# A change to a kernel

A Trainium2 kernel in raw Bass. Each change is traced through the code before it is run; then its result is given, and at the end why.

## The inputs

From the reference program:

~~~python
D_MODEL = 2048
BATCH = 1
SEQ = 256
DEPTH = 1
DEC_BATCH = 8
DEC_SEQ = 8
PAST_LEN = 2048
PAGE_SIZE = 128
MIX_WIDTH = D_MODEL // 2
RWKV_HEAD_DIM = 64
RWKV_HEADS = MIX_WIDTH // RWKV_HEAD_DIM
DECAY_RANK = 64
AAA_RANK = 64
GATE_RANK = 128
SGU_CHUNK = 128
SGU_GROUPS = 8
SGU_GROUP_DIM = MIX_WIDTH // SGU_GROUPS
XATTN_HEADS = 4
XATTN_HEAD_DIM = MIX_WIDTH // XATTN_HEADS
MEM_LEN = 256
N_BRANCH = 3
D_FF = 11 * D_MODEL // 4
CONV_WIDTH = 3
RMS_EPS = 1e-6
LN_EPS = 1e-5
GN_EPS = 64e-5
N_SHIFT = 3 * MIX_WIDTH + DECAY_RANK + AAA_RANK + GATE_RANK
N_IN = N_SHIFT + 2 * MIX_WIDTH + MIX_WIDTH + N_BRANCH * D_MODEL
kernel_name = 'rwkv7_sgu_memxattn_gated_hybrid_step'
_drawn_inputs = setup_inputs
def setup_inputs(seed: int = 0) -> dict:
    key = jax.random.key(seed)
    ks = iter(jax.random.split(key, 48))
    f32 = jnp.float32
    L, D, W, F2 = DEPTH, D_MODEL, MIX_WIDTH, 2 * D_FF
    nrm = lambda shape, s: jax.random.normal(next(ks), shape, f32) * s
    gain = lambda shape: 1.0 + nrm(shape, 0.05)
    return {
        'x_prompt': nrm((BATCH, SEQ, D), 1.0),
        'x_sample': nrm((DEC_BATCH, DEC_SEQ, D), 1.0),
        'mem_prompt': nrm((BATCH, MEM_LEN, D), 1.0),
        'state_wkv': nrm((L, DEC_BATCH, RWKV_HEADS, RWKV_HEAD_DIM, RWKV_HEAD_DIM), 0.3),
        'state_shift': nrm((L, DEC_BATCH, N_SHIFT), 1.0),
        'cache_mem_k': nrm((L, DEC_BATCH, MEM_LEN, XATTN_HEADS, XATTN_HEAD_DIM), 1.0),
        'cache_mem_v': nrm((L, DEC_BATCH, MEM_LEN, XATTN_HEADS, XATTN_HEAD_DIM), 1.0),
        'state_ffn_conv': nrm((L, DEC_BATCH, CONV_WIDTH - 1, F2), 1.0),
        'g_pre_mix': gain((L, D)),
        'w_in': nrm((L, D, N_IN), D ** -0.5),
        'mu_shift': jax.random.uniform(next(ks), (L, N_SHIFT), f32),
        'w0': jax.random.uniform(next(ks), (L, W), f32, -5.0, -0.5),
        'w_decay': nrm((L, DECAY_RANK, W), DECAY_RANK ** -0.5),
        'a0': nrm((L, W), 0.5),
        'w_aaa': nrm((L, AAA_RANK, W), AAA_RANK ** -0.5),
        'w_gate': nrm((L, GATE_RANK, W), GATE_RANK ** -0.5),
        'k_k': 0.85 + nrm((L, W), 0.05),
        'k_a': gain((L, W)),
        'r_k': nrm((L, RWKV_HEADS, RWKV_HEAD_DIM), 0.1),
        'lnx_w': gain((L, W)),
        'lnx_b': nrm((L, W), 0.02),
        'sgu_g': gain((L, W)),
        'sgu_b': nrm((L, W), 0.02),
        'w_s': nrm((L, SGU_GROUPS, SGU_CHUNK, SGU_CHUNK), SGU_CHUNK ** -0.5),
        'b_s': 1.0 + nrm((L, SGU_GROUPS, SGU_CHUNK), 0.1),
        'g_mem': gain((L, D)),
        'w_mem_k': nrm((L, D, W), D ** -0.5),
        'w_mem_v': nrm((L, D, W), D ** -0.5),
        'w_branch': nrm((L, N_BRANCH, W, D), W ** -0.5),
        'w_out': nrm((L, D, D), D ** -0.5),
        'g_post_mix': gain((L, D)),
        'g_pre_ffn': gain((L, D)),
        'w_up': nrm((L, D, F2), D ** -0.5),
        'conv_w': nrm((L, CONV_WIDTH, F2), CONV_WIDTH ** -0.5),
        'conv_b': nrm((L, F2), 0.02),
        'w_down': nrm((L, D_FF, D), D_FF ** -0.5),
        'g_post_ffn': gain((L, D)),
    }
def setup_inputs(seed=0):
    import zlib
    import numpy as np
    out = dict(_drawn_inputs(seed))
    spreads = {}
    factors = {'lnx_b': 6.371, 'sgu_b': 2.835, 'conv_b': 3.433}
    for name, (base, spread) in spreads.items():
        noise = np.random.default_rng([zlib.crc32(name.encode()), seed]).standard_normal(out[name].shape)
        drawn = base * np.exp(spread * noise) if base else spread * noise
        out[name] = __import__('jax').numpy.asarray(drawn.astype(out[name].dtype))
    for name, factor in factors.items():
        out[name] = (out[name] * factor).astype(out[name].dtype)
    return out
~~~

## The kernel

This version passes the check below. Parts that the changes do not touch are left out, as marked.

~~~python
from contextlib import ExitStack, contextmanager
import concourse.bass as bass
from concourse import mybir
F32 = mybir.dt.float32
F32R = mybir.dt.float32r
ALU = mybir.AluOpType
ACT = mybir.ActivationFunctionType
AX_X = mybir.AxisListType.X
ds = bass.ds
P = 128
D = 2048
KD = D // P
TP, NB, TB = 256, 8, 8
TS = NB * TB
T = TP + TS
W = D // 2
KW = W // P
# ... lines 18 to 24 left out
XT_ = T + 24
# ... lines 26 to 37 left out
U_BR = [66, 90, 114]
# ... lines 39 to 48 left out
for _name, _n in PARAMS:
# ... lines 50 to 52 left out
class Prog:
# ... lines 54 to 59 left out
    def do(self, ins, name=None):
        name = name or self.own
        ins.then_inc(self.sem(name), 1)
        self.n[name] = self.n.get(name, 0) + 1
        self.eng.wait_ge(self.sem(name), self.value(name))
    @contextmanager
    def loop(self, start, end, per):
        with self.eng.Fori(start, end) as i:
            first = {m: self.n.get(m, 0) for m in per}
# ... lines 69 to 71 left out
            before = dict(self.n)
# ... lines 73 to 78 left out
def hybrid_step(nc, A, O):
    ctx = ExitStack()
    with ctx:
        sems = {}
        def S(name):
            if name not in sems:
                sems[name] = ctx.enter_context(nc.semaphore(name))
            return sems[name]
# ... lines 87 to 98 left out
        qr = sb("q", [P, KW * XT_])
# ... lines 100 to 105 left out
        blk = sb("head_ones", [P, P])
# ... lines 107 to 140 left out
        def lin(c, k, i):
            return c if not k else k * i + c
        def load_unit(sp, src, c, k=0, i=0):
            if c >= 2 or k:
                count = lin(c - 1, k, i)
# ... lines 146 to 149 left out
                sp.wait_ge(S("lo_done"), count)
            sp.dma_start(raw[c % 2][:, :].rearrange("p (k n) -> p k n", n=src.shape[2]), src)\
              .then_inc(S(f"raw_loaded{c % 2}"), 16)
        def pe_left(eng, c, k, i, parts_k):
            if c >= NS or k:
                eng.wait_ge(S("parts"), lin(parts_of(c - NS), parts_k, i))
        def hi_unit(act, c, k=0, i=0, pk=None):
            if c >= U_END:
                return
# ... lines 159 to 170 stand in the diff
        def bank_free(pe, t, k=0, i=0):
            if t >= 4:
                pe.wait_ge(S(f"tile_out{t % 4}"), lin(t // 4, k // 4, i))
        def three(pe, out, a_hi, a_lo, b_hi, b_lo, first, last):
            pe.matmul(out, a_hi, b_hi, start=first, stop=False)
            pe.matmul(out, a_hi, b_lo, start=False, stop=False)
            return pe.matmul(out, a_lo, b_hi, start=False, stop=last)
        def pe_group_steps(pe, u, t, xh, xl, units, uk=0, tk=0, i=0, chunks=None):
            for h in range(units):
                pe.wait_ge(S("hi_done"), lin(u + h + 1, uk, i))
                s = (u + h) % NS
                for c in range(2):
# ... lines 183 to 193 left out
                    if c == 0:
                        pe.wait_ge(S("lo_done"), lin(u + h + 1, uk, i))
# ... lines 196 to 205 left out
        def tile_ready(eng, u, pk=0, i=0, part=2):
            eng.wait_ge(S("parts"), lin(parts_of(u) if part == 2 else parts_of(u) - 2 + part, pk, i))
        def kv(w, k0, n0, nk=8, nn=256):
            return w.rearrange("(kt p) n -> p kt n", p=P)[:, k0:k0 + nk, ds(n0, nn) if not isinstance(n0, int) else slice(n0, n0 + nn)]
        x_tok = [wk[:, 896:896 + D], wk[:, 896 + D:896 + 2 * D], qr[0:TS, 0:D]]
        x_turn = x_tok[0:2] + [qr[:, 0:D]]
# ... lines 212 to 387 left out
        def mem_pe(pe):
            for u in range(16):
# ... lines 390 to 400 left out
                for tt in range(2):
# ... lines 402 to 417 left out
                    if tt == 0:
                        pe.wait_ge(S("lo_done"), u + 1)
# ... lines 420 to 505 left out
        def mem_pool(pool):
            for t in range(8):
                pool.wait_ge(S(f"tile_out{t % 4}"), t // 4 + 1)
                g, tt = t // 2, t % 2
                dst = O["mem_k"] if g < 2 else O["mem_v"]
# ... lines 511 to 533 left out
        AT_STEP, _n = {}, 0
# ... lines 535 to 539 left out
        class Beside:
            def __init__(self, lag, unit, group):
                self.n, self.lag, self.unit, self.group = 0, lag, unit, group
            def due(self, step):
                while self.n < UNITS_W and 8 * (self.n + 1) + self.lag <= step:
                    self.unit(self.n)
                    if self.n % 2:
                        self.group(self.n // 2)
                    self.n += 1
            def before(self, name):
                self.due(AT_STEP[name])
        def beside_act(act):
            def unit(n):
                hi_unit(act, U_W + n + 2)
            def group(g):
                for c in range(2):
                    b = (T_W + 2 * g + c) % 4
                    tile_ready(act, U_W + 2 * g + 1, part=c + 1)
                    if g < 4:
                        act.activation(q[:, 2 * g + c, 0:T], bank[b][:, 0:T], ACT.Copy).then_inc(S(f"tile_out{b}"), 1)
# ... lines 560 to 565 left out
                    act.activation(last_t.rearrange("p (s k) -> p s k", s=NB + 1)[:, :, k],
                                   bank[b][:, TP - 1:T].rearrange("p (s t) -> p s t", t=1)[:, 0:65:8, 0], ACT.Copy)\
                       .then_inc(S("rw_part"), 1)
            return Beside(1, unit, group)
        def beside_dve(dve):
            def unit(n):
                lo_unit(dve, U_W + n + 2)
# ... lines 573 to 586 left out
        wa_in, sg = qr[:, 0:T], qr[:, T:2 * T]
        s0t = qr[:, 896:1408].rearrange("p (b v) -> p b v", b=NB)
        alm = qr[:, 1408:1920].rearrange("p (b t) -> p b t", b=NB)
        st_all = qr[:, 1920:2176]
# ... lines 591 to 595 left out
        v_, alp, be, ka, rh, t_x, t_ad, t_bd, t_bo, t_rt, t_bk, ka_t, t_ck, bon = [wslot(n) for n in range(2, 16)]
        v_t, t_a2, t_b2, alp_t = v_, t_x, be, t_bo
# ... lines 598 to 603 left out
        kkv, av = rw[:, 24, 0:T], rw[:, 25, 0:T]
        sq = qr[:, 2316:2636]
        wlr = qr[:, 640:896]
        pend_p, pend_s = qr[:, 2176:2180], qr[:, 2180:2188]
        sp_out = qr[0:64, 2188:2316]
        s_out = zz[0:64, 640:1664]
# ... lines 610 to 617 stand in the diff
        OUT, OUT_A = {}, {}
# ... lines 619 to 628 stand in the diff
            pool.wait_ge(S("shift_stage"), 2)
            pool.dma_start(O["shift_p"], sh_stage[0:KSH, 0:128]).then_inc(S("shift_stored"), 16)
            pool.dma_start(O["shift_s"][0:102, :], sh_stage[KSH:128, 0:128]).then_inc(S("shift_stored"), 16)
            pool.dma_start(O["shift_s"][102:208, :], sh_stage[0:106, 128:256]).then_inc(S("shift_stored"), 16)
        def wkv_pool(pool, pp):
            def load_low(j):
                n = slice(128 * j, 128 * j + 128)
                pool.dma_start(wlr[0:64, 0:128], A["w_decay"][:, n]).then_inc(S("pair_in"), 16)
                pool.dma_start(wlr[64:128, 0:128], A["w_aaa"][:, n]).then_inc(S("pair_in"), 16)
            def load_state(j):
                for h in range(2):
                    dst = s0raw.rearrange("v (b h k) -> v b h k", b=NB, h=2)[:, :, h, :]
                    pool.dma_start(dst, A["state_wkv"][:, 2 * j + h].rearrange("b v k -> v b k")).then_inc(S("pair_in"), 16)
            def load_gate(j):
                pool.dma_start(wlr[:, 128:256], A["w_gate"][:, 128 * j:128 * j + 128]).then_inc(S("gate_in"), 16)
# ... lines 644 to 650 left out
            for j in range(KW):
                pool.wait_ge(S("wkv_ps"), PS0 + NPR * j + PR["bonus"] + 1)
                load_low(min(j + 1, KW - 1))
                pool.wait_ge(S("wkv_ps"), PS0 + NPR * j + PR["s0t"] + 1)
                load_state(min(j + 1, KW - 1))
# ... lines 656 to 663 stand in the diff
                    src = s_out.rearrange("v (b h k) -> v b h k", b=NB, h=2)[:, :, h, :]
                    pool.dma_start(O["wkv_s"][:, 2 * j + h].rearrange("b v k -> v b k"), src).then_inc(S("state_stored"), 16)
                pool.dma_start(O["wkv_p"][2 * j:2 * j + 2].rearrange("h v k -> v h k"),
                               sp_out.rearrange("v (h k) -> v h k", h=2)).then_inc(S("state_stored"), 16)
                if j + 1 < KW:
                    pool.wait_ge(S("wkv_ps"), PS0 + NPR * (j + 1))
                    load_gate(j + 1)
                if j == 3:
                    pool.wait_ge(S("parts"), parts_of(U_BR[1] - 1))
                    for n, dst in enumerate((bh, bl)):
                        pool.dma_start(dst[:, :, :].rearrange("p k t -> p (k t)"), A["sgu_parts"][n]).then_inc(S("sgu_back"), 16)
        def row_(tile):
            return rw[:, slice(tile, tile + 1) if isinstance(tile, int) else ds(tile, 1), 0:T].rearrange("p k t -> p (k t)")
        def prepare_kk(dve, vv, j):
            vv.do(dve.tensor_scalar(kkv, row_(j + 8), pcol("k_k", j), None, ALU.mult))
            vv.do(dve.tensor_tensor(sq, kkv, kkv, ALU.mult), "kk_sq")
        def prepare_logs(dve, vv, j):
# ... lines 681 to 697 stand in the diff
            vv.do(dve.scalar_tensor_tensor(out=alp, in0=kkv, scalar=-1.0, in1=ldx, op0=ALU.mult, op1=ALU.mult))
            vv.do(dve.tensor_copy(alm_own, alp[:, TP:T].rearrange("p (b t) -> p b t", b=NB)))
        def prepare_ops(dve, vv, j):
            vv.do(dve.tensor_tensor(ka, row_(j + 8), cum, ALU.mult))
            vv.do(dve.tensor_tensor(be, av, cum, ALU.mult))
            vv.do(dve.tensor_tensor(rh, row_(j), pt, ALU.mult), "ops_ready")
        def prepare_rest(dve, vv, j):
            vv.do(dve.scalar_tensor_tensor(out=rk, in0=row_(j), scalar=pcol("r_k", j), in1=row_(j + 8), op0=ALU.mult,
                                           op1=ALU.mult), "rk_ready")
            vv.do(dve.tensor_copy(pend_p, pt[:, 0:TP].rearrange("p (c t) -> p c t", c=NCK)[:, :, CH - 1]))
            vv.do(dve.tensor_copy(pend_s, pt[:, TP:T].rearrange("p (b t) -> p b t", b=NB)[:, :, TB - 1]))
        alm_own = qr[:, 1408:1408 + 72 * NB].rearrange("p (b t) -> p b t", b=NB)[:, :, 0:TB]
        def wkv_start_dve(dve, vv, beside):
# ... lines 711 to 713 left out
            prepare_kk(dve, vv, 0)
            vv.do(dve.memset(alm, 0.0))
            vv.do(dve.memset(st_[0], 0.0), "ring_out")
            vv.do(dve.memset(st_[1], 0.0), "gated_out")
# ... lines 718 to 735 stand in the diff
            dve.wait_ge(S("mix_zero"), 1)
        STEPS = {"bonus": 8, "A2": 3, "RT1": 3, "RT2": 3, "Q": 3, "XB": 3, "alT": 4, "Z3": 4, "S1": 3, "S2": 3, "S3": 3,
                 "g": 5, "mean": 2, "var": 1}
        HELD = {"alT": 4, "g": 3}
        STEPS = {PR[_n]: v for _n, v in STEPS.items()}
        assert sum(STEPS.values()) == 48, sum(STEPS.values())
        UNIT_END = [next(p for p in range(NPR) if sum(STEPS.get(x, 0) for x in range(p + 1)) >= 8 * (j + 1)) for j in range(6)]
        def wkv_dve(dve, vv, n):
# ... lines 744 to 750 stand in the diff
                    dve.wait_ge(S("wkv_ps"), PS0 + NPR * i + PR[name] + 1)
                def tt(o, a, b, op, sem=None):
                    vv.do(dve.tensor_tensor(o, a, b, op), sem)
                def plain(o, name, n=T):
                    ps(name)
                    vv.do(dve.tensor_copy(o[:, 0:n], pbank(name)[:, 0:n]), "ring_out")
                def plus(o, name, n=T):
                    ps(name)
                    tt(o[:, 0:n], o[:, 0:n], pbank(name)[:, 0:n], ALU.add, "ring_out")
                def c3(ap):
                    return ap.rearrange("p (c t) -> p c t", t=CH)
                def part(o, name, at, chunks, m, sem=None):
                    k = len(chunks)
                    m = m[:, chunks[0]:chunks[0] + k, :] if len(m.shape) == 3 else bmid(m[:, :], k)
                    tt(c5(o)[:, chunks[0]:chunks[0] + k], c3(pbank(name)[:, at:at + 64 * k]), m, ALU.mult, sem)
                for name, cs in (("ABt", TURNED), ("ABs", UPRIGHT)):
                    k, states = 64 * len(cs), tuple(c for c in cs if c < NCK)
                    ps(name)
                    part(t_ad, name, 0, cs, m_ad)
                    part(t_bd, name, k, cs, m_bd)
                    part(t_bo, name, k, states, m_bo, "ring_out")
                for name, cs in (("beCt", TURNED), ("beCs", UPRIGHT)):
                    k = 64 * len(cs)
                    ps(name)
                    vv.do(dve.tensor_copy(zc3[:, cs[0]:cs[-1] + 1, 0:64], c3(pbank(name)[:, 0:k])))
                    tt(zc3[:, cs[0]:cs[-1] + 1, 64:128], c3(pbank(name)[:, k:2 * k]), m_in[:, cs[0]:cs[-1] + 1, :], ALU.mult, "ring_out")
                tt(c5(t_rt), c5(t_ad), bmid(m_id[:, :], NC), ALU.add)
                plain(t_a2, "A2")
                plain(t_b2, "B2")
                for name, cs in (("BCt", TURNED), ("BCs", UPRIGHT)):
                    ps(name)
                    part(t_bk, name, 0, cs, m_st)
                    part(t_ck, name, 64 * len(cs), cs, m_in, "ring_out")
# ... lines 784 to 793 stand in the diff
                ps("Z0s")
                vv.do(dve.tensor_copy(zc[:, 512:640], pbank("Z0s")[:, 0:128]), "ring_out")
                weights_low(1)
                plain(t_ad, "Q2", TP)
# ... lines 798 to 819 stand in the diff
                def state(c):
                    ps(f"S{c}")
                    vv.do(dve.scalar_tensor_tensor(out=st_[c], in0=pbank(f"S{c}")[:, 0:64], scalar=pend_p[:, c:c + 1],
                                                   in1=st_[c], op0=ALU.mult, op1=ALU.add), "ring_out")
# ... lines 824 to 844 stand in the diff
                                               op0=ALU.add, op1=ALU.mult))
                ps("mean")
                vv.do(dve.scalar_tensor_tensor(out=ym, in0=pbank("mean")[:, 0:T], scalar=-1.0 / HD, in1=y_,
                                               op0=ALU.mult, op1=ALU.add), "ring_out")
                tt(ysq, ym, ym, ALU.mult, "ym_sq")
                ps("trp")
                dve.wait_ge(S("state_free"), i + 1)
                vv.do(dve.tensor_copy(sp_out, pbank("trp")[0:64, 0:128]), "ring_out")
                vv.do(dve.scalar_tensor_tensor(out=ym, in0=ym, scalar=pcol("lnx_w", i), in1=bank[6][:, 0:T],
                                               op0=ALU.mult, op1=ALU.mult))
# ... lines 855 to 865 stand in the diff
                 "sam_ready": 1, "y_out": 1, "ym_sq": 1, "gated_out": 1, "gate_free": 4}
        def shift_act(act, aa):
            act.wait_ge(S("last_ps"), 1)
            aa.do(act.activation(sh_stage[:, 0:128], bank[4][:, 0:128], ACT.Copy), "shift_stage")
            aa.do(act.activation(sh_stage[0:106, 128:256], bank[4][0:106, 128:256], ACT.Copy), "shift_stage")
        def prepare_act(act, aa, j, ps=None, beside=None):
            if beside:
                beside.before("wq")
            if ps:
                i = j - 1
# ... lines 876 to 889 stand in the diff
            aa.do(act.activation(ldx, pbank("z")[:, 0:T], ACT.Tanh, scale=0.5,
                                 bias=half_b[:, ds(j, 1) if ps else slice(0, 1)]), "low_out")
            if ps:
                ps("za")
            else:
# ... lines 895 to 911 stand in the diff
                ps("mean")
                act.wait_ge(S("ring_out"), OUT0 + N_OUT * j)
                aa.do(act.activation(ysq, ysq, ACT.Sqrt), "gn_sqrt")
                for m in range(2):
                    ps(f"tr{m}")
                    aa.do(act.activation(s_out[:, 512 * m:512 * m + 512], pbank(f"tr{m}")[0:64, :], ACT.Copy), "turned_out")
            else:
                aa.do(act.activation(v_, row_(j + 16), ACT.Copy), "turned_out")
            act.wait_ge(S("ops_ready"), j + 1)
            aa.do(act.activation(v_, row_(j + 16), ACT.Copy), "v_copied")
        def wkv_act(act, aa, n):
            with aa.loop(4 * n, 4 * n + 4, {"act": 2, "low_out": 2, "exps": 3, "kk_root": 1, "v_copied": 1, "gn_sqrt": 1, "turned_out": N_OUT_A}) as i:
                units = [0]
                def stream(p):
# ... lines 926 to 928 left out
                def ps(name):
                    stream(PR[name])
                    act.wait_ge(S("wkv_ps"), PS0 + NPR * i + PR[name] + 1)
                prepare_act(act, aa, i + 1, ps)
# ... lines 933 to 936 left out
        def wkv_start_pe(pe, steps):
# ... lines 938 to 942 left out
            pe.wait_ge(S("pair_in"), 64)
            for h, name in enumerate(("z", "za")):
                r = slice(64 * h, 64 * h + 64)
                pe.matmul(pbank(name)[:, 0:T], wlr[r, 0:128], wa_in[r, :], start=True, stop=True).then_inc(S("wkv_ps"), 1)
            products(STEPS_RW["wq"])
            pe.wait_ge(S("kk_sq"), 1)
            pe.matmul(pbank("ssq")[:, 0:T], blk[:, :], sq, start=True, stop=True).then_inc(S("wkv_ps"), 1)
            products(ALL_W)
            pe.wait_ge(S("low_out"), 2)
        def wkv_pe(pe, n):
            u, t = U_BR[n], T_BR[n]
            for i in range(4 * n, 4 * n + 4):
# ... lines 955 to 965 left out
                def wait(name, value):
                    pe.wait_ge(S(name), value)
                def begin(name, *needs, ahead=0):
                    p = PR[name]
                    assert p == done[0] + ahead, name
                    for _ in range(STEPS.get(p, 0) - HELD.get(name, 0)):
                        next(steps, None)
                    if p < 3:
                        wait("ring_out", OUT0 + N_OUT * i)
                        wait("turned_out", OUT0_A + N_OUT_A * i)
                    need = list(needs)
                    if p >= 3 and name not in ("g", "beCs"):
                        before = list(PR)[p - 3]
                        if before in ("g", "beCs"):
# ... lines 980 to 985 stand in the diff
                    if by_dve:
                        wait("ring_out", OUT0 + N_OUT * i + 1 + max(by_dve))
                    if by_act:
                        wait("turned_out", OUT0_A + N_OUT_A * i + 1 + max(by_act))
                    return pbank(name)
                def end(ins):
                    ins.then_inc(S("wkv_ps"), 1)
                    done[0] += 1
# ... lines 994 to 1000 left out
                def each(name, a, b, needs=(), n=NC):
                    o = begin(name, *needs)
# ... lines 1003 to 1017 left out
                def both(turned, upright, a1, b1, a2, b2):
                    t, s = begin(turned), begin(upright, ahead=1)
                    if turned == "ABt":
                        wait("ops_ready", i + 1)
# ... lines 1022 to 1039 left out
                def apply(name, factor, chunks, *needs):
                    o = begin(name, *needs)
                    for n, c in enumerate(chunks):
                        last = heads(o[:, 128 * n:128 * n + 128], [(ch(factor, c), zc[:, 128 * c:128 * c + 128])])
                    end(last)
# ... lines 1045 to 1050 stand in the diff
                each("B2", t_ad, t_bd)
                both("BCt", "BCs", ka, alp, ka, rh)
                each("RT1", t_b2, t_rt, ("B2",))
                each("B4", t_a2, t_b2)
                o_t, o = begin("vkt"), begin("vks", ahead=1)
                wait("v_copied", i + 1)
# ... lines 1057 to 1062 left out
                into_chunk(ch(o, 3), ch(ka, 2), m_id, 2)
                last_t = into_chunk(ch(o_t, 3), ch(ka, 1), m_id, 1)
# ... lines 1065 to 1070 stand in the diff
                    last = pe.transpose(o[:, 64 * b:64 * b + 64], s0raw[:, 128 * b:128 * b + 128], ident[64:128, 64:128])
                end(last)
                each("Q", t_rt, t_bo, ("RT2",), NCK)
                each("QT", t_bo, t_rt, (), NCK)
                apply("Z0", t_rt, range(NCK))
                apply("Z0s", t_rt, range(NCK, NC))
                each("Q2", t_b2, t_a2, ("QT",), NCK)
                each("QT2", t_a2, t_b2, (), NCK)
                each("XB", t_bk, v_t)
                apply("Z1", t_b2, range(NCK), "Z0s")
                each("QT4", t_ad, t_bd, ("QT2",), NCK)
                o = begin("alT")
                into_chunk(ch(o, 1), ch(alp, 2), m_id, 2)
                into_chunk(ch(o, 2), ch(alp, 3), m_id, 3).then_inc(S("al_upright"), 1)
                for _ in range(HELD["alT"]):
                    next(steps, None)
# ... lines 1087 to 1100 stand in the diff
                o_t, o = begin("St", "Z3"), begin("Ss", ahead=1)
                wait("turned_out", OUT0_A + N_OUT_A * i + 1 + OUT_A["alT"])
# ... lines 1103 to 1106 left out
                def from_al(o, c):
                    return out_of_chunk(o, ch(alp_t, c - 1), zb(c), c)
# ... lines 1109 to 1119 left out
                def state(c):
                    o = begin(f"S{c}", f"S{c - 1}" if c > 1 else "St", *(["Ss"] if c == 2 else []))
                    end(heads(o[:, 0:64], [(ch(step_, c - 1), st_[c - 1])]))
                state(1)
                o = begin("X1")
# ... lines 1125 to 1129 left out
                o = begin("S4", "X1")
                wait("sam_ready", i + 1)
                wait("gated_out", i + 1)
# ... lines 1133 to 1140 left out
                o = begin("X", "S2")
# ... lines 1142 to 1146 left out
                wait("ring_out", OUT0 + N_OUT * i + 1 + OUT["X"])
# ... lines 1148 to 1157 left out
                wait("y_out", i + 1)
                wait("gate_in", 16 * i + 16)
# ... lines 1160 to 1170 left out
                wait("ym_sq", i + 1)
# ... lines 1172 to 1298 left out
            def end(ins):
                ins.then_inc(S("sgu_ps"), 1)
# ... lines 1301 to 1356 left out
        def attn_pool(pool):
            def load(b, dst, cache, mem, sem):
                src = A[cache][b].rearrange("(m p) h d -> p m (h d)", p=P) if b < NB else O[mem].rearrange("(m p) c -> p m c", p=P)
                pool.dma_start(dst, src).then_inc(S(sem), 16)
# ... lines 1361 to 1468 left out
            def end(ins):
                ins.then_inc(S("at_ps"), 1)
# ... lines 1471 to 1580 left out
        def branch_act_unit(act, j, i):
            hi_unit(act, U_BR[0] + j + 2, 6, i)
            if j % 3 == 1:
                for c in range(2):
                    t = T_BR[0] + 4 * (j // 3) + c
                    tile_ready(act, U_BR[0] + j, 12, i, c + 1)
                    act.wait_ge(S("gate_free"), 4 * i + 2 * (j // 3) + c + 1)
                    act.activation(gs[:, c, :], bank[t % 4][:, 0:T], ACT.Tanh, scale=0.5).then_inc(S(f"tile_out{t % 4}"), 1)
        def add_branch(dve, vv, n, g, c, i):
# ... lines 1590 to 1592 left out
            tile_ready(dve, U_BR[0] + 3 * g + 2, 12, i, c + 1)
# ... lines 1594 to 1599 left out
        def branch_pe(pe):
            with pe.Fori(8, 12) as i:
                for g in range(2):
                    pe_group(pe, U_BR[0] + 3 * g, T_BR[0] + 4 * g, ah, al_, 2, 6, 8, i)
                    pe.wait_ge(S("bl_ready"), 2)
                    pe_group(pe, U_BR[0] + 3 * g + 2, T_BR[0] + 4 * g + 2, bh, bl, 1, 6, 8, i)
        def branch_act(act, aa):
            tile_ready(act, U_BR[2] - 1)
            act.wait_ge(S("gated_out"), KW + 1)
            aa.do(act.activation(bh[:, :, :], rw[:, 0:KW, 0:T], ACT.Copy), "bh_ready")
# ... lines 1610 to 1618 left out
        def out_hi_part(act, aa, c):
            act.wait_ge(S("gate_free"), 38 + 4 * c)
            aa.do(act.activation(ah[:, 4 * c:4 * c + 4, :], mix[:, 4 * c:4 * c + 4, :], ACT.Copy, scale=0.5), "mx_hi")
# ... lines 1622 to 1625 left out
        def branch_dve(dve, vv):
            dve.wait_ge(S("bh_ready"), 2)
            vv.do(dve.tensor_tensor(bl[:, :, :], rw[:, 0:KW, 0:T], bh[:, :, :], ALU.subtract), "bl_ready")
# ... lines 1629 to 1635 stand in the diff
                lo_unit(dve, U_BR[0] + 2 + h, 6, 11)
            for c in range(2):
                add_branch(dve, vv, 2, 0, c, 11)
            for h in range(2):
                lo_unit(dve, U_BR[0] + 5 + h, 6, 11)
# ... lines 1641 to 1644 left out
            lo_unit(dve, U_BR[0] + 7, 6, 11)
# ... lines 1646 to 1649 left out
        def square_act(act, n, src, k=0, i=0):
            act.wait_ge(S("squares_added"), lin(n + (3 if n >= KD else 1), k, i))
            act.activation(gs[:, n % 2, :], src, ACT.Square).then_inc(S("tile_squares"), 1)
        def add_squares_dve(dve, n, k=0, i=0):
            dve.wait_ge(S("tile_squares"), lin(n + 1, k, i))
            dve.wait_ge(S("squares_added"), lin(n + (4 if n >= KD else 2), k, i))
            dve.tensor_tensor(red, red, gs[:, n % 2, :], ALU.add).then_inc(S("squares_added"), 1)
        def start_squares_dve(dve, before):
            for n in range(2):
                dve.memset(red, 0.0).then_inc(S("squares_added"), 1)
                dve.wait_ge(S("squares_added"), before + n + 1)
# ... lines 1661 to 1664 left out
        def out_act(act, aa):
            out_hi_part(act, aa, 3)
            shift_act(act, aa)
            aa.do(act.activation(half_b[:, 0:1], ones[:, 0:1], ACT.Sqrt))
            with act.Fori(0, 4) as i:
                for g in range(2):
                    hi_unit(act, U_OUT + 2 * g + 2, 4, i)
                    for c in range(2):
# ... lines 1673 to 1675 left out
                        act.activation(mo[:, ds(4 * i + 2 * g + c, 1), :].rearrange("p k t -> p (k t)"),
                                       bank[t % 4][:, 0:T], ACT.Copy, scale=prm[:, ds(4 * i + COL["g_post_mix"] + 2 * g + c, 1)])\
# ... lines 1678 to 1802 left out
        def first_up_pe(pe, u, t):
            for c in range(2):
                bank_free(pe, t + c)
            for h in range(2):
# ... lines 1807 to 1815 left out
                pe.wait_ge(S("lo_done"), u + h + 1)
# ... lines 1817 to 1827 left out
        def down_tile_pe(pe, u, tt, g, c4, at=0, k=0, i=0):
            if c4 == 0:
                pe.wait_ge(S("lo_done"), lin(u + g + 1, 12 if k else 0, i))
# ... lines 1831 to 1837 left out
        def down_pe(pe, u, t, k=0, i=0, c=0):
            pe.wait_ge(S("ff_lo"), lin(c, 2 if k else 0, i))
# ... lines 1840 to 1909 left out
        def ffn_act(act, aa):
            def rows(u, t, q, g, k=0, i=0):
                tk, pk = (24, 32) if k else (0, 0)
                for c in range(2):
                    l, b = 2 * g + c, (t + c) % 4
                    if q >= 4:
                        act.wait_ge(S("ext_free"), lin(q + c - 3, 8 if k else 0, i))
                    tile_ready(act, u, pk, i, c + 1)
                    act.activation(ext[:, l, 2:2 + TP], bank[b][:, 0:TP], ACT.Copy)
                    act.activation(smp_c(ext)[:, l, :, 2:2 + TB], bank[b][:, TP:T].rearrange("p (b t) -> p b t", b=NB),
                                   ACT.Copy).then_inc(S(f"tile_out{b}"), 1)
# ... lines 1921 to 1969 left out
            for n in range(16):
# ... lines 1971 to 1976 left out
                elif 8 <= n < 12:
                    f = n - 8
                    act.wait_ge(S("lo_done"), U_END - 1)
# ... lines 1980 to 1987 left out
        def ffn_dve(dve, vv):
            def conv(t, q, k=0, i=0):
                l, half = q % 4, q // 4 % 2
                dst = cval if half else cgate
                dve.wait_ge(S(f"tile_out{t % 4}"), lin(t // 4 + 1, 6 if k else 0, i))
# ... lines 1993 to 2018 left out
            def down_tile(u, t, g, c, k=0, i=0):
                tt = t + 4 * g + c
                b = tt % 4
                dve.wait_ge(S("parts"), lin(parts_of(u + g) - 3 + c, 32 if k else 0, i))
                f = facc[:, 4 * g + c, :]
                dve.tensor_tensor(f, f, bank[b][:, 0:T], ALU.add).then_inc(S(f"tile_out{b}"), 1)
                dve.wait_ge(S(f"tile_out{b}"), lin(tt // 4 + 1, 6 if k else 0, i))
# ... lines 2026 to 2122 left out
        def end_sp(sp):
# ... lines 2124 to 2128 left out
            for n in range(12):
                c, k = n // 3, n % 3
                sp.wait_ge(S("y_done"), n + 1)
                dst = O["y_p"][128 * k:128 * k + 128, 512 * c:512 * c + 512] if k < 2 else O["y_s"][:, 512 * c:512 * c + 512]
                sp.dma_start(dst, y_stage[k][:, 512 * c:512 * c + 512]).then_inc(S("stored"), 16)
# ... lines 2134 to 2281 left out
~~~

## The check

Each version is built for the chip and then run in the instruction-level simulator with its race detector on. The run must end, and the outputs must be finite and agree with the reference within bounds. A version can fail by a data race, a semaphore race, a deadlock, NaN or inf, wrong values, a read of memory that it has not written, or a refusal by the build. The simulator fills memory that was never written with NaN and refuses most reads of bytes that still belong to an earlier tile.

## Change 1, to the kernel above

~~~diff
--- before.py
+++ after.py
@@ -159,12 +159,10 @@
             act.wait_ge(S(f"raw_loaded{c % 2}"), lin(16 * (c // 2 + 1), 8 * k, i))
             pe_left(act, c, k, i, 2 * k if pk is None else pk)
             act.activation(hi[c % NS][:, :], raw[c % 2][:, :], ACT.Copy).then_inc(S("hi_done"), 1)
-        def lo_unit(dve, c, k=0, i=0, pk=None, in_turn=False):
+        def lo_unit(dve, c, k=0, i=0, pk=None):
             if c >= U_END:
                 return
             dve.wait_ge(S("hi_done"), lin(c + 1, k, i))
-            if in_turn:
-                dve.wait_ge(S("lo_done"), lin(c, k, i))
             pe_left(dve, c, k, i, 2 * k if pk is None else pk)
             dve.tensor_tensor(lo[c % NS][:, :], raw[c % 2][:, :], hi[c % NS][:, :], ALU.subtract)\
                .then_inc(S("lo_done"), 1)
@@ -610,8 +608,8 @@
         s0raw = zz[64:128, 640:1664]
         RING = (4, 5, 7)
         PR = {}
-        for _n in ["bonus", "ABt", "ABs", "beCt", "beCs", "A2", "B2", "BCt", "BCs", "RT1", "B4", "vkt", "vks", "RT2", "s0t",
-                   "Q", "QT", "Z0", "Z0s", "Q2", "QT2", "XB", "Z1", "QT4", "alT", "Z2", "z", "za", "ssq", "Z3", "X4", "St", "Ss",
+        for _n in ["bonus", "ssq", "ABt", "ABs", "beCt", "beCs", "A2", "B2", "BCt", "BCs", "RT1", "B4", "vkt", "vks", "z", "za", "RT2", "s0t",
+                   "Q", "QT", "Z0", "Z0s", "Q2", "QT2", "XB", "Z1", "QT4", "alT", "Z2", "Z3", "X4", "St", "Ss",
                    "S1", "X1", "S2", "S4", "S3", "X", "g", "mean", "trp", "var", "tr0", "tr1"]:
             PR[_n] = len(PR)
         NPR = len(PR)
@@ -619,10 +617,10 @@
         for _n in PR:
             if _n in ("bonus", "vkt", "vks", "s0t", "alT", "tr0", "tr1"):
                 OUT_A[_n] = len(OUT_A)
-            elif _n not in ("z", "za", "g"):
+            elif _n not in ("z", "za", "g", "ssq"):
                 OUT[_n] = len(OUT)
         N_OUT, N_OUT_A = len(OUT), len(OUT_A)
-        PS0, OUT0, OUT0_A = 3, 2, 1
+        PS0, OUT0, OUT0_A = 3, 1, 1
         def pbank(name):
             return bank[6] if name in ("g", "beCs") else bank[RING[PR[name] % 3]]
         def shift_pool(pool):
@@ -656,8 +654,6 @@
                 if j:
                     pool.wait_ge(S("state_stored"), 48 * j)
                 pp.do(pool.memset(rwr[:, KSH * T + 250:KSH * T + 251], 0.0), "state_free")
-                for h in (3, 4, 5):
-                    lo_unit(pool, U_BR[j // 4] - 24 * (j // 4) + h + 2, 6, j, in_turn=True)
                 pool.wait_ge(S("turned_out"), OUT0_A + N_OUT_A * (j + 1))
                 pool.wait_ge(S("ring_out"), OUT0 + N_OUT * j + OUT["trp"] + 1)
                 for h in range(2):
@@ -681,17 +677,17 @@
             dve.wait_ge(S("low_out"), 2 * j + 2)
             vv.do(dve.tensor_scalar(ldx, ldx, -0.5 * C_DECAY, -0.5 * C_DECAY, ALU.mult, ALU.add))
             vv.do(dve.tensor_tensor_scan(cum, m_sc[:, :], ldx, 0.0, ALU.mult, ALU.add))
-        def prepare_shifted(dve, vv, j):
             vv.do(dve.tensor_tensor(ldx, cum, ldx, ALU.subtract), "logs")
+        def prepare_norm(dve, vv, j):
+            dve.wait_ge(S("kk_root"), j + 1)
+            vv.do(dve.reciprocal(sq, sq))
+            vv.do(dve.scalar_tensor_tensor(out=kkv, in0=sq, scalar=1e12, in1=kkv, op0=ALU.min, op1=ALU.mult))
+        def prepare_k(dve, vv, j, first=False):
+            dve.wait_ge(S("low_out"), 2 * j + 2)
             vv.do(dve.tensor_scalar(av, av, 0.5, 0.5, ALU.mult, ALU.add))
-        def prepare_k(dve, vv, j, first=False):
             tmp = t_bd if first else row_(j + 15)
             vv.do(dve.tensor_scalar(tmp, av, -1.0, pcol("k_a", j), ALU.add, ALU.mult))
             vv.do(dve.scalar_tensor_tensor(out=row_(j + 8), in0=tmp, scalar=1.0, in1=row_(j + 8), op0=ALU.add, op1=ALU.mult))
-        def prepare_norm(dve, vv, j):
-            dve.wait_ge(S("kk_root"), j + 1)
-            vv.do(dve.reciprocal(sq, sq))
-            vv.do(dve.tensor_tensor(kkv, kkv, sq, ALU.mult))
             vv.do(dve.tensor_tensor(av, kkv, av, ALU.mult))
         def prepare_al(dve, vv, j):
             dve.wait_ge(S("exps"), 3 * (j + 1))
@@ -718,18 +714,16 @@
             for c in range(2):
                 vv.do(dve.memset(gs[:, c, :], 0.0), "gate_free")
             beside.before("wq")
-            dve.wait_ge(S("wkv_ps"), 3)
-            vv.do(dve.tensor_scalar(sq, pbank("ssq")[:, 0:T], 1e-24, None, ALU.max), "ring_out")
             prepare_logs(dve, vv, 0)
-            prepare_shifted(dve, vv, 0)
             beside.due(AT_STEP["wq"] + 8)
+            prepare_norm(dve, vv, 0)
+            beside.due(AT_STEP["wq"] + 12)
             prepare_k(dve, vv, 0, True)
-            beside.due(AT_STEP["wq"] + 12)
-            prepare_norm(dve, vv, 0)
             prepare_al(dve, vv, 0)
             beside.due(AT_STEP["wq"] + 20)
+            prepare_rest(dve, vv, 0)
             prepare_ops(dve, vv, 0)
-            prepare_rest(dve, vv, 0)
+            prepare_kk(dve, vv, 1)
             beside.due(10 ** 6)
             for t in range(4):
                 dve.wait_ge(S(f"tile_out{t}"), 14 if t >= 2 else 15)
@@ -744,7 +738,7 @@
             u = U_BR[n]
             with vv.loop(4 * n, 4 * n + 4, PER_V) as i:
                 def weights_low(j):
-                    lo_unit(dve, u - 24 * n + j + 2, 6, i, in_turn=j == 0)
+                    lo_unit(dve, u - 24 * n + j + 2, 6, i)
                 def branch(g, c):
                     add_branch(dve, vv, n, g, c, i)
                 def ps(name):
@@ -784,10 +778,11 @@
                 weights_low(0)
                 plus(t_rt, "RT1")
                 plain(t_bd, "B4")
-                plus(t_rt, "RT2")
                 dve.wait_ge(S("turned_out"), OUT0_A + N_OUT_A * i + OUT_A["bonus"] + 1)
                 tt(bon, bon, row_(i + 16), ALU.mult)
-                prepare_kk(dve, vv, i + 1)
+                prepare_norm(dve, vv, i + 1)
+                plus(t_rt, "RT2")
+                prepare_k(dve, vv, i + 1)
                 plain(t_a2, "Q", TP)
                 plain(t_b2, "QT", TP)
                 plain(zc, "Z0", 512)
@@ -798,22 +793,19 @@
                 plain(t_bd, "QT2", TP)
                 plain(t_x, "XB")
                 plus(zc, "Z1", 512)
+                prepare_logs(dve, vv, i + 1)
                 plain(t_rt, "QT4", TP)
                 plus(zc, "Z2", 512)
                 weights_low(2)
-                ps("ssq")
-                vv.do(dve.tensor_scalar(sq, pbank("ssq")[:, 0:T], 1e-24, None, ALU.max), "ring_out")
                 plus(zc, "Z3", 512)
                 ps("X4")
                 tt(t_x[:, TP:T], t_x[:, TP:T], pbank("X4")[:, 0:64], ALU.add, "ring_out")
-                prepare_logs(dve, vv, i + 1)
                 ps("St")
                 tt(c3(st_all[:, 0:128]), c3(pbank("St")[:, 0:128]), bc(pend_p[:, 0:2], CH), ALU.mult)
                 tt(step_[:, 0:64], pbank("St")[:, 128:192], m_id[:, :], ALU.add, "ring_out")
                 ps("Ss")
                 tt(c3(st_all[:, 128:256]), c3(pbank("Ss")[:, 0:128]), bc(pend_p[:, 2:4], CH), ALU.mult)
                 tt(c3(step_[:, 64:192]), c3(pbank("Ss")[:, 128:256]), bmid(m_id[:, :], 2), ALU.add, "ring_out")
-                prepare_shifted(dve, vv, i + 1)
                 dve.wait_ge(S("turned_out"), OUT0_A + N_OUT_A * i + OUT_A["s0t"] + 1)
                 tt(sam, bmid(t_x[:, TP:T], NB), bc(m_e8[:, :], HD), ALU.mult)
                 tt(vtm, bmid(v_t[:, TP:T], NB), bc(m_e8[:, :], HD), ALU.mult, "sam_ready")
@@ -824,21 +816,21 @@
                 state(1)
                 ps("X1")
                 tt(t_x[:, 64:128], t_x[:, 64:128], pbank("X1")[:, 0:64], ALU.add, "ring_out")
-                prepare_k(dve, vv, i + 1)
                 state(2)
                 branch(0, 0)
+                weights_low(3)
                 ps("S4")
                 tt(sam, pbank("S4")[:, :].rearrange("p (b v) -> p b v", b=NB), s0t, ALU.add)
                 tt(sam, sam, bc(pend_s, HD), ALU.mult, "ring_out")
                 state(3)
                 ps("X")
                 tt(t_x[:, 128:TP], t_x[:, 128:TP], pbank("X")[:, 0:128], ALU.add, "ring_out")
-                branch(0, 1)
-                prepare_norm(dve, vv, i + 1)
                 prepare_al(dve, vv, i + 1)
                 dve.wait_ge(S("y_ps"), i + 1)
                 vv.do(dve.tensor_copy(y_, bank[6][:, 0:T]), "y_out")
+                branch(0, 1)
                 prepare_rest(dve, vv, i + 1)
+                weights_low(4)
                 branch(1, 0)
                 ps("g")
                 vv.do(dve.scalar_tensor_tensor(out=bon, in0=bon, scalar=pcol("lnx_b", i), in1=bank[6][:, 0:T],
@@ -855,11 +847,13 @@
                 ps("var")
                 vv.do(dve.tensor_scalar(ysq, pbank("var")[:, 0:T], 1.0 / HD, GN_EPS, ALU.mult, ALU.add), "ring_out")
                 prepare_ops(dve, vv, i + 1)
+                prepare_kk(dve, vv, i + 2)
                 branch(1, 1)
                 dve.wait_ge(S("gn_sqrt"), i + 1)
                 vv.do(dve.reciprocal(ysq, ysq))
                 tt(ym, ym, ysq, ALU.mult)
                 tt(row_(i), ym, bon, ALU.add, "gated_out")
+                weights_low(5)
         def bmid(ap, n):
             return ap.rearrange("p (o t) -> p o t", o=1).broadcast_to([ap.shape[0], n, ap.shape[1]])
         PER_V = {"dve": 33, "kk_sq": 1, "logs": 1, "ring_out": N_OUT, "rk_ready": 1, "ops_ready": 1,
@@ -876,14 +870,13 @@
                 ps("bonus")
                 act.wait_ge(S("gated_out"), j)
                 aa.do(act.activation(bon, pbank("bonus")[:, 0:T], ACT.Copy), "turned_out")
+                ps("ssq")
+                aa.do(act.activation(sq, pbank("ssq")[:, 0:T], ACT.Sqrt), "kk_root")
                 for name, c, k in (("vkt", 0, 128), ("vks", 128, 192)):
                     ps(name)
                     o = pbank(name)
                     aa.do(act.activation(v_t[:, c:c + k], o[:, 0:k], ACT.Copy))
                     aa.do(act.activation(ka_t[:, c:c + k], o[:, k:2 * k], ACT.Copy), "turned_out")
-                for name, dst, n in (("s0t", qr[:, 896:1408], 512), ("alT", alp_t, 192)):
-                    ps(name)
-                    aa.do(act.activation(dst[:, 0:n], pbank(name)[:, 0:n], ACT.Copy), "turned_out")
                 ps("z")
             else:
                 act.wait_ge(S("wkv_ps"), 1)
@@ -895,17 +888,20 @@
                 act.wait_ge(S("wkv_ps"), 2)
             aa.do(act.activation(av, pbank("za")[:, 0:T], ACT.Tanh, scale=0.5,
                                  bias=half_b[:, ds(j + 8, 1) if ps else slice(8, 9)]), "low_out")
+            if ps:
+                ps("s0t")
+                aa.do(act.activation(qr[:, 896:1408], pbank("s0t")[:, :], ACT.Copy), "turned_out")
+                ps("alT")
+                aa.do(act.activation(alp_t[:, 0:192], pbank("alT")[:, 0:192], ACT.Copy), "turned_out")
             act.wait_ge(S("logs"), j + 1)
             aa.do(act.activation(pt, cum, ACT.Exp), "exps")
             aa.do(act.activation(cum, cum, ACT.Exp, scale=-1.0), "exps")
             aa.do(act.activation(ldx, ldx, ACT.Exp), "exps")
             if beside:
                 beside.due(AT_STEP["wq"] + 12)
-            if ps:
-                act.wait_ge(S("ring_out"), OUT0 + N_OUT * (j - 1) + OUT["ssq"] + 1)
-            else:
-                act.wait_ge(S("ring_out"), 2)
-            aa.do(act.activation(sq, sq, ACT.Sqrt), "kk_root")
+            if not ps:
+                act.wait_ge(S("wkv_ps"), 3)
+                aa.do(act.activation(sq, pbank("ssq")[:, 0:T], ACT.Sqrt), "kk_root")
             if beside:
                 beside.due(10 ** 6)
             if ps:
@@ -980,6 +976,8 @@
                             before = list(PR)[p - 6]
                         if before in ("z", "za"):
                             wait("low_out", 2 * i + 3 + (before == "za"))
+                        elif before == "ssq":
+                            wait("kk_root", i + 2)
                         else:
                             need.append(before)
                     by_dve, by_act = [OUT[m] for m in need if m in OUT], [OUT_A[m] for m in need if m in OUT_A]
@@ -1045,6 +1043,9 @@
                 o = begin("bonus")
                 wait("rk_ready", i + 1)
                 end(pe.matmul(o[:, 0:T], blk[:, :], rk, start=True, stop=True))
+                o = begin("ssq")
+                wait("kk_sq", i + 2)
+                end(pe.matmul(o[:, 0:T], blk[:, :], sq, start=True, stop=True))
                 both("ABt", "ABs", alp, be, be, alp)
                 both("beCt", "beCs", be, None, be, rh)
                 each("A2", t_bd, t_ad, ("ABs",))
@@ -1065,6 +1066,11 @@
                 into_chunk(ch(o, 4), ch(ka, 3), m_id, 3)
                 end(last_t)
                 end(into_chunk(ch(o, 5), ch(ka, 4), m_id, 4))
+                o = begin("z")
+                wait("pair_in", 64 * i + 128)
+                end(pe.matmul(o[:, 0:T], wlr[0:64, 0:128], wa_in[0:64, :], start=True, stop=True))
+                o = begin("za")
+                end(pe.matmul(o[:, 0:T], wlr[64:128, 0:128], wa_in[64:128, :], start=True, stop=True))
                 each("RT2", t_bd, t_rt, ("B4",))
                 o = begin("s0t")
                 for b in range(NB):
@@ -1087,14 +1093,6 @@
                 wait("al_upright", i + 1)
                 end(into_chunk(ch(o, 0), ch(alp, 1), m_id, 1))
                 apply("Z2", t_bd, range(NCK), "Z1")
-                o = begin("z")
-                wait("pair_in", 64 * i + 128)
-                end(pe.matmul(o[:, 0:T], wlr[0:64, 0:128], wa_in[0:64, :], start=True, stop=True))
-                o = begin("za")
-                end(pe.matmul(o[:, 0:T], wlr[64:128, 0:128], wa_in[64:128, :], start=True, stop=True))
-                o = begin("ssq")
-                wait("kk_sq", i + 2)
-                end(pe.matmul(o[:, 0:T], blk[:, :], sq, start=True, stop=True))
                 apply("Z3", t_rt, range(NCK), "Z2")
                 o = begin("X4", "s0t")
                 end(heads(o[:, 0:64], [(alm[:, b, :], s0t[:, b, :]) for b in range(NB)]))
@@ -1629,7 +1627,7 @@
             with vv.loop(8, 11, {"gate_free": 4}) as i:
                 for g in range(2):
                     for h in range(3):
-                        lo_unit(dve, U_BR[0] + 3 * g + 2 + h, 6, i, in_turn=g + h == 0)
+                        lo_unit(dve, U_BR[0] + 3 * g + 2 + h, 6, i)
                     for c in range(2):
                         add_branch(dve, vv, 2, g, c, i)
             for h in range(3):
~~~

### Trace

1. Hunks in order.
 - `lo_unit`: loses `in_turn` and its `lo_done` wait.
 - `PR`: `ssq` moves to position 1, and `z`, `za` move between `vks` and `RT2`. This renumbers the ring banks 4, 5, 7.
 - `OUT`: `ssq` leaves it, and `OUT0` goes from 2 to 1.
 - `wkv_pool`: loses three `lo_unit` calls.
 - `prepare_*`: regrouped. The norm uses `min 1e12` after the reciprocal, on `sq` and `kkv`.
 - `wkv_start_dve`: the clamp is gone, the order changes, and `prepare_kk(1)` is added.
 - `wkv_dve`: `weights_low(3..5)` are added, the prepares move, and `prepare_kk(i + 2)` comes at the end.
 - `prepare_act`: the `ssq` root comes straight from PSUM, and `z`/`za` come before `s0t`/`alT`.
 - `begin`: gains a `kk_root` case.
 - PE body: `ssq` after `bonus`, and `z`, `za` before `RT2`.
 - `branch_dve`: `in_turn` dropped.

2. New numbering: bonus 0, ssq 1, ABt 2, ABs 3, beCt 4, beCs 5, A2 6, B2 7, BCt 8, BCs 9, RT1 10, B4 11, vkt 12, vks 13, z 14, za 15, RT2 16, s0t 17, Q 18, QT 19, Z0 20, Z0s 21, Q2 22, QT2 23, XB 24, Z1 25, QT4 26, alT 27, Z2 28, Z3 29, X4 30, St 31, Ss 32, S1 33, X1 34, S2 35, S4 36, S3 37, X 38, g 39, up to tr1 at 44. There are still 45 entries. The start code's z, za, ssq fall on banks 7, 4, 5, which are distinct.

3. Does ring reuse still have a wait for each predecessor? beCt (4) follows ssq (1) and takes `wait("kk_root", i + 2)`. s0t (17) follows z and waits `low_out` 2i+3. Q (18) follows za and waits 2i+4. BCt (8) sees beCs at 5 and falls back to ABt at 2, the same bank 7. RT2 (16) follows vks, which is in `OUT_A`. Each is covered.

4. `ring_out`: the start increments it once, at `memset(st_[0])`, because the clamp is gone. That matches `OUT0` = 1. Each trip loses the `ssq` increment, and `N_OUT` shrinks by one with it.

5. Does `"dve": 33` still hold? Own-semaphore steps before: logs 2, shifted 1, k 2, norm 3, total 8. After: logs 2, k 4, norm 2, total 8. It holds.

6. `kk_sq`: the start gives 2 and trip i ends at i+3, while PE waits for i+2, which is `prepare_kk(i+1)`. `kk_root`: start 1, trip i gives i+2, and `prepare_norm(i+1)` waits i+2. Both counts fit. `prepare_kk(i+2)` overwrites `sq` and `kkv` only after `prepare_norm` and `prepare_al` on the same engine, each closed by the wait in `do`.

7. `prepare_k(i+1)` writes `row_(i+16)` as scratch. Its last readers are ACT's copy to `v_` and the `bon` multiply. ACT's copy comes before the `turned_out` increment for `bonus` on which DVE waits, and the `bon` multiply stands before `prepare_k`. `prepare_kk(i+1)` read the raw `row_(i+9)` in the previous trip. No conflict shows.

8. `lo_done`: Pool no longer increments it in this phase, and the remaining units are issued by DVE in order 0 to 5. The Trainium skill's PSUM page states that the VectorE queue is strict FIFO, so the dropped turn wait is not needed between units of one engine. Unit ends fall at RT2, alT, S1, S3 and var for units 1 to 5, and each new `weights_low` stands after the ring step that ends the unit it depends on.

9. `branch(0, 1)` now stands after the `y_ps` wait. Whether PE's held steps in `g` need that bank before `y_ps` depends on lines which are left out. This stays open.

10. Now the moved `z` on PE. Its wait came along unchanged: `wait("pair_in", 64 * i + 128)`. Who supplies that count? Pool's `load_low` gives 2 × 16 = 32, and `load_state` gives 2 × 16 = 32. In its loop Pool does:
 - `pool.wait_ge(S("wkv_ps"), PS0 + NPR * j + PR["bonus"] + 1)`, then `load_low(min(j + 1, KW - 1))`;
 - `pool.wait_ge(S("wkv_ps"), PS0 + NPR * j + PR["s0t"] + 1)`, then `load_state(min(j + 1, KW - 1))`.
 The order in the Pool loop is not changed by the diff.

11. Before the loop: `wkv_start_pe` waits `pair_in` ≥ 64, which is one `load_low(0)` plus one `load_state(0)`. The preamble, lines 644 to 650, is left out, so could it hold more? `s0raw` and `wlr` are single buffers, so pair 1 cannot be preloaded over pair 0. The count also fits the consumers: `s0t` of trip i carries no `pair_in` wait of its own, and in the passing version it rests on trip i−1's `z` wait of 64i+64, exactly the completion of state i from a start of 64. The start is 64.

12. Trip i = 0 by hand. `wkv_ps` starts at 3. PE ends bonus, so `wkv_ps` = 4, Pool issues `load_low(1)`, and `pair_in` climbs to 96. Pool then waits `wkv_ps` ≥ 3 + 0 + 17 + 1 = 21. PE goes on through ssq to vks, 14 products (0 to 13), so `wkv_ps` = 17. PE then begins `z` and waits `pair_in` ≥ 128. The missing 32 come only from `load_state(1)`, which waits for 21. The products that would bring 18 to 21 are z, za, RT2 and s0t, all behind PE's own wait.

13. Can anything else release it? In the loop the increments of `wkv_ps` come from PE's `end`, and the printed increments of `pair_in` come from those two loaders. PE's instruction stream is in order at a wait, so s0t cannot be reached. In the old order z stood at 26, after s0t at 14, so `load_state` could run first. The move crossed that wait and the cycle closes: PE z → pair_in → Pool `load_state` → s0t → PE z.

14. Does a different failure come earlier? The changed start code counts out (steps 4 and 6), and the steps of trip 0 before `z` have matching waits. With PE stopped, ACT stops at `ps("z")` and DVE at the `kk_root`, low-rank or RT2 waits, so no bad value reaches an output first.

15. Weighing: the cycle in steps 10 to 13 is certain on every schedule and is met in the first pair. The open point in step 9 lies later. The forecast is a hang in trip 0, with PE waiting for 128 on `pair_in` at 96 and Pool waiting for 21 on `wkv_ps` at 17.

Verdict before the run: it deadlocks (chance of passing: 4 in 100).

### Result

The version deadlocked.

~~~text
DeadlockException: Deadlock detected!
simulate(): machine quiescent with 38 timeline(s) still parked — deadlock:
  core 0 I-10559: parked on SemWait { wait: SyncWait { sync_type: semaphore, id: 127, ant_name: Some("pair_in"), wait_mode: sem_ge_imm, wait_value: Some(128), wait_reg: None }, receive_overhead_ns: 29 }
  core 0 I-18844: parked on SemWait { wait: SyncWait { sync_type: semaphore, id: 131, ant_name: Some("wkv_ps"), wait_mode: sem_ge_reg, wait_value: None, wait_reg: Some("Activation_tmp_2045") }, receive_overhead_ns: 4 }
  core 0 I-243: parked on SemWait { wait: SyncWait { sync_type: semaphore, id: 131, ant_name: Some("wkv_ps"), 
~~~

## Trying a fix

Steps 10 to 13 already found this fault. The message's first line, `pair_in` at wait_value 128, is PE's moved `z` wait in trip 0. The first `wkv_ps` line names a register, and the last is cut. `z` needs only `load_low`, count 64 * i + 96; the state load's completion must still be waited for later.

~~~diff
--- before.py
+++ after.py
@@ -1068,5 +1068,5 @@
                 end(into_chunk(ch(o, 5), ch(ka, 4), m_id, 4))
                 o = begin("z")
-                wait("pair_in", 64 * i + 128)
+                wait("pair_in", 64 * i + 96)
                 end(pe.matmul(o[:, 0:T], wlr[0:64, 0:128], wa_in[0:64, :], start=True, stop=True))
                 o = begin("za")
@@ -1094,4 +1094,5 @@
                 end(into_chunk(ch(o, 0), ch(alp, 1), m_id, 1))
                 apply("Z2", t_bd, range(NCK), "Z1")
+                wait("pair_in", 64 * i + 128)
                 apply("Z3", t_rt, range(NCK), "Z2")
                 o = begin("X4", "s0t")
~~~

At `z` exactly 64 * i + 96 has been issued, so the wait covers every load in flight; `load_state(i + 1)` follows `s0t`, hence that wait. The second wait stands where `z` stood and orders the last state load before later use of `zz`. Both loads can run by then. The risk lies in faults the hang hid: earlier writes to `ldx`, `cum` and `pt`, whose places are left out, and `branch(0, 1)` after `y_ps`. Chance of passing: 74 in 100.

The patched version failed with a data race.

~~~text
RaceCondition: Single-core race (core 0)
READ(rw) without proper synchronization with prior op WRITE(rw) which is DVE instruction #1077, but this READ is only synchronized with DVE instructions through #1076.
Prior Instruction I-5251 : DVE TensorScalarPtr out=[dt.float32@rw_set+7680:[[8576, 128], [1, 320]]] in=[dt.float32@rw_set:R[DVE_tmp_5258][[8576, 128], [1, 320]], dt.float32@prm_set:R[DVE_tmp_5264][[514, 128], [1, 1]]] op0=AluOpType.mult reverse0=False op1=AluOpType.bypass reverse1=False apply_transpose=False is_tensor_scalar_addr=False is_scalar_tensor_tensor=False is_tensor_tensor_scan=False negate_second_output=False  update:S[dve]++1
Current Instruction I-2392 : ACT Activation out=[dt.float32@work_set+640:[[5120, 128], [1, 320]]] in=[dt.float32@rw_set:R[Activation_tmp_2390][[8576, 128], [1, 320]], 0, 1, 0] func=ActivationFunctionType.Copy  update:S[v_copied]++1
~~~

### A second try, on top of the first

The run shows the first fault gone; one it hid now shows. The prior instruction, #1077, writes `rw_set+7680`, row 24 at 320 columns: `kkv`, in `prepare_kk`. The current one is ACT's `v_copied` copy of `row_(j + 16)`. In trip 7, j is 8, so it reads row 24 too. It waits only for `ops_ready` at j + 1, which covers `rh`, evidently #1076. The change put `prepare_kk(i + 2)` directly after it. A repair must put that write after the copy: `v_copied` is 1 after the start and i + 2 after trip i. The wait belongs after the `gated_out` step, so nothing the copy could need stands behind it. The start's `prepare_kk(1)` is safe: ACT copies row 16 there.

~~~diff
--- before.py
+++ after.py
@@ -848,5 +848,4 @@
                 vv.do(dve.tensor_scalar(ysq, pbank("var")[:, 0:T], 1.0 / HD, GN_EPS, ALU.mult, ALU.add), "ring_out")
                 prepare_ops(dve, vv, i + 1)
-                prepare_kk(dve, vv, i + 2)
                 branch(1, 1)
                 dve.wait_ge(S("gn_sqrt"), i + 1)
@@ -854,4 +853,6 @@
                 tt(ym, ym, ysq, ALU.mult)
                 tt(row_(i), ym, bon, ALU.add, "gated_out")
+                dve.wait_ge(S("v_copied"), i + 2)
+                prepare_kk(dve, vv, i + 2)
                 weights_low(5)
         def bmid(ap, n):
~~~

The wait orders the write of `kkv` after ACT's copy in every trip, trip 7 included. ACT reaches the copy after `gn_sqrt`, `tr0` and `tr1`, whose printed needs DVE has met by then, and PE's next `ssq` waits for `kk_sq` as before. The step counts stay equal. The remaining risk is a further hidden fault after the loop or in a left-out line. The previous run evidently reached the last trip, which weighs for a pass. Chance of passing: 82 in 100.

The patched version passed the check.

The run confirms both cures in the simulator; a chip did not run the patched version. It adds more order than needed: only in trip 7 does the copy read `kkv`, yet DVE waits for it in every trip. "A repair must put that write after the copy" is too strict: a write of `kkv` between `prepare_al` and the `ops_ready` increment would be ordered before the copy by the wait that ACT already has. The second `pair_in` wait is not needed before trip 7 either: the next trip's `z` wait covers that state. "nothing the copy could need" and the trip 7 load's later use rest on left-out lines.

## Why change 1 failed

The first rule comes from the code: a wait must not need an increment that its own engine's later work releases. In the kernel that passed first, `s0t` stood at 14 and `z` at 26, so the state load was released first. A chip would hang too (not run); the Trainium skill's page on debugging hangs lists unsatisfiable semaphore waits as a cause.

The second rule: a wait orders only what stands before the increment it counts. Before the change each `kkv` write of a trip stood before `ops_ready`.

The trace in hindsight. The forecast was right, by the true cause. Step 12 decided it, and its numbers hold. Step 6 missed a reader of `kkv`, ACT's copy in trip 7; the deadlock in trip 0 hid that race until the second run. One loose statement is in step 14: DVE stops at "the `kk_root`, low-rank or RT2 waits". Since `ssq` is product 1 and precedes `z`, ACT can raise `kk_root` to 2, so DVE passes it and stops at `ps("RT2")`, which needs 3 + 16 + 1 = 20.

Step 11's start of 64 rested partly on left-out lines; the parked wait and the passing run agree with it. Step 8's unit dependence also rested on left-out `NS`. Step 9's doubt is settled for the simulator by the patched version, which keeps `branch(0, 1)` there and passes.

To carry over. When a product moves earlier in an in-order engine's stream and carries a counted wait with it, recount which loads can have been issued by then, and check that none is released by a product now standing behind that wait. When a write moves behind the increment that covered it, look for every reader of its bytes, the last trip's register-indexed rows included.
